# A change to a kernel

A Trainium2 kernel in raw Bass. Each change is traced through the code before it is run; then its result is given, and at the end why.

## The inputs

From the reference program:

~~~python
D_MODEL = 1024
BATCH = 1
SEQ = 512
DEPTH = 2
GRID_W = 64
CTX_LEN = 256
N_EVEN = (DEPTH + 1) // 2
N_ODD = DEPTH // 2
N_MOD = 6
ATT_WIDTH = D_MODEL // 2
HY_WIDTH = D_MODEL - ATT_WIDTH
ATT_V_DIM = 128
ATT_HEADS = ATT_WIDTH // ATT_V_DIM
ATT_QK_DIM = ATT_V_DIM // 2
Q_COLS = ATT_HEADS * 2 * ATT_QK_DIM
K_COLS = ATT_HEADS * 2 * ATT_QK_DIM
V_COLS = ATT_HEADS * ATT_V_DIM
KV_START = Q_COLS
HY_START = Q_COLS + K_COLS + V_COLS
HY_COLS = 3 * HY_WIDTH
IN_COLS = HY_START + HY_COLS
Q_BLOCK = 128
ROPE_BASE = 10000.0
HY_POS_EMB = 33
HY_FILTER_HIDDEN = 64
HY_SHORT_CONV = 3
HY_DECAY_TARGET = 1e-2
HY_FAST_DECAY_PCT = 0.3
HY_SLOW_DECAY_PCT = 1.5
HY_FILTER_STD = 0.005
POOL_WINDOWS = (2, 4, 8, 16)
POOL_GROUPS = len(POOL_WINDOWS)
POOL_GROUP_DIM = D_MODEL // POOL_GROUPS
D_FF = 4 * D_MODEL
NORM_EPS = 1e-6
SUBLN_EPS = 1e-5
LRU_WIDTH = D_MODEL
LRU_BLOCKS = 8
LRU_BLOCK_W = LRU_WIDTH // LRU_BLOCKS
CONV_W = 4
LRU_C = 8.0
MLA_HEADS = 8
QK_NOPE = 128
QK_ROPE = 64
def setup_inputs(seed=0):
    out = dict(first_inputs(seed))
    for name, value in second_inputs(seed + 1).items():
        if name != "x":
            out[name + "_2"] = value
    return out
def setup_inputs(seed=0):
    import zlib
    import numpy as np
    out = dict(_drawn_inputs(seed))
    spreads = {}
    factors = {'norm1_g': 3.292,
     'mix_b_out': 6.543,
     'lam_q1': 7.462,
     'lam_k1': 3.005,
     'lam_q2': 8.0,
     'lam_k2': 6.724,
     'subln_g': 5.003,
     'hy_conv_b': 8.0,
     'hy_pos_b1': 8.0,
     'hy_freq1': 8.0,
     'hy_pos_b2': 7.807,
     'hy_freq2': 8.0,
     'pool_scale': 4.847,
     'conv_b_2': 4.994,
     'lru_ba_2': 47.095,
     'lru_bx_2': 21.934,
     'q_norm_g_2': 8.0,
     'kv_norm_g_2': 8.0,
     'final_norm_g_2': 26.456}
    for name, (base, spread) in spreads.items():
        noise = np.random.default_rng([zlib.crc32(name.encode()), seed]).standard_normal(out[name].shape)
        drawn = base * np.exp(spread * noise) if base else spread * noise
        out[name] = jnp.asarray(drawn.astype(out[name].dtype))
    for name, factor in factors.items():
        out[name] = (out[name] * factor).astype(out[name].dtype)
    return out
~~~

## The kernel

This version passes the check below. Parts that the changes do not touch are left out, as marked.

~~~python
import math
import numpy as np
import concourse.bass as bass
from concourse import mybir
D, T, C = 1024, 512, 256
P = 128
KD = D // P
FF = 4 * D
F2 = -(-8 * D // (3 * 256)) * 256
SLOT = 2048
RING = 3
ADA_COLS = 384
# ... lines 13 to 15 left out
MODS_N = 6 * D // P
# ... lines 17 to 61 left out
def make_stages():
# ... lines 63 to 73 left out
    for (i, s), count in zip(late, (1, 1, 3, 3, 5, 5, 3, 3, 3, 2, 1)):
# ... lines 75 to 77 left out
    for n, first in enumerate((5, 9, 18)):
        section = [(st, s) for st in stages[first:first + 4] for s in range(st.slots)][1:-1]
        for i, (st, s) in enumerate(section):
            at, to = (MODS_N * j // len(section) for j in (i, i + 1))
            st.ada[s] = [(n + 1, m, LATE_N + n * MODS_N + m) for m in range(at, to)]
# ... lines 83 to 88 left out
class Signal:
    def __init__(self, nc, ctx, name, step=1):
        self.sem = ctx.enter_context(nc.semaphore(name))
        self.step, self.raised, self.seen = step, 0, {}
    def next(self, me, n=1):
        self.seen[me.name] = self.seen.get(me.name, 0) + n
        return self.seen[me.name] * self.step
class Engine:
# ... lines 97 to 99 left out
    def count(self, ins, sig):
        sig.raised += 1
        self.last = (sig, sig.raised)
        return ins
# ... lines 104 to 106 left out
def build(nc, a, out):
# ... lines 108 to 112 left out
    with ctx:
# ... lines 114 to 117 left out
        def place(name, shape, dt=f32, at=None):
            size = 4 * int(np.prod(shape[1:]))
            where = cursor[0] if at is None else at
            if at is None:
# ... lines 122 to 127 left out
        xh = place("x_hi", [P, KD, T], f32r, at=first_at)
        taps_sum = place("taps_sum", [P, 4, T], at=first_at + 4 * 4 * T)
# ... lines 130 to 132 left out
        xl = place("x_lo", [P, KD, T], f32r, at=xz_at)
        raw_at = cursor[0]
        raw = place("w_raw", [P, RING, SLOT])
        wl = place("w_lo", [P, RING, SLOT], f32r, at=raw_at)
        wh_at = cursor[0]
        wh = place("w_hi", [P, RING, SLOT], f32r)
        ring_f = place("ring_f32", [P, RING, 4, T], at=wh_at)
# ... lines 140 to 142 left out
        big = place("big", [P, 32, T])
# ... lines 144 to 146 left out
        extra = place("extra", [P, 6, T], at=ada_at)
        staging = place("staging", [P, 2, T])
        rstd = place("rstd", [P, T])
        sq = place("squares", [P, 2, T])
        t1 = place("t1", [P, T])
        ones = place("ones", [P, P])
# ... lines 153 to 162 left out
        gainc = place("gain_ctx", [P, 8])
# ... lines 164 to 171 left out
        hid_h = place("hidden_hi", [P, 16, T], f32r, at=big_at)
        hid_l = place("hidden_lo", [P, 16, T], f32r, at=big_at + 4 * 16 * T)
        ch = place("ctx_hi", [P, KD, C], f32r, at=small_at)
        cz = place("ctx_mod", [P, KD, C], at=small_at + 4 * KD * C)
        cl = place("ctx_lo", [P, KD, C], f32r, at=small_at + 4 * KD * C)
# ... lines 177 to 183 left out
        def B(i, n=T):
            return ps[:, i, 0:n]
# ... lines 186 to 188 left out
        def S(name, step=1):
            if name not in signals:
                signals[name] = Signal(nc, ctx, name, step)
            return signals[name]
# ... lines 193 to 210 left out
        sites = [Site(n, *x) for n, x in enumerate((
# ... lines 212 to 214 left out
        site_of = {x.g0: x for x in sites}
        merged = sites[2]
        x_used, scaled = S("x_used"), S("scaled")
        part_squared, part_hi = S("part_squared"), S("part_hi")
        sum_added = S("sum_added")
# ... lines 220 to 233 left out
        exp_rows = (big[:, 30, :], big[:, 31, :], sq[:, 0, :])
# ... lines 235 to 271 left out
        def _(eng):
# ... lines 273 to 338 left out
            for st in mlp1:
                load_stage(st, 4 if st is mlp1[0] else 0)
# ... lines 341 to 347 left out
            for st in mlp2:
                load_stage(st, 2 if st is mlp2[0] else 0)
            for l in range(2):
# ... lines 351 to 354 left out
                for st in hybrid[l][:4]:
                    load_stage(st, 3 if st is hybrid[l][0] else 0)
# ... lines 357 to 404 left out
        def _(eng):
            me = engines["tensor"]
            me.e = eng
            mm = nc.tensor.matmul
            def banks_free(g):
# ... lines 410 to 412 left out
                elif st.takes:
# ... lines 414 to 416 left out
            def three(o, w_h, w_l, x_h, x_l, first, last):
                mm(o, w_h, x_h, start=first, stop=False)
                mm(o, w_h, x_l, start=False, stop=False)
                return mm(o, w_l, x_h, start=False, stop=last)
            def slot(st, s, x_h, x_l, wait_k=None, x_read=None, order=None):
                g = st.slot0 + s
                r, b = g % 2, g % RING
                eng.wait_ge(w_split.sem, g + 1)
                if g >= 2:
                    banks_free(g - 2)
                if st.name == "v":
                    for o in range(KEYS1 // P):
                        dst = ps[:, 2 * r + (0, 1, 4)[o // 2], (o % 2) * 256:(o % 2) * 256 + 256]
                        for k in range(st.kt):
                            w = slice(k * 256, k * 256 + 256)
                            t = slice(o * P, o * P + P) if o < 4 else slice((o - 4) * P, (o - 3) * P)
                            t_h, t_l = (x_h[:, k, t], x_l[:, k, t]) if o < 4 else (ch[:, k, t], cl[:, k, t])
                            ins = three(dst, t_h, t_l, wh[:, b, w], wl[:, b, w], k == 0, k == st.kt - 1)
                else:
                    order = order or range(st.kt)
                    for k in order:
                        if wait_k:
                            wait_k(k)
                        for m in range(st.mt):
                            w = slice((k * st.mt + m) * P, (k * st.mt + m + 1) * P)
                            ends = (k == order[0], k == order[-1])
                            ins = three(B(2 * r + m), wh[:, b, w], wl[:, b, w], x_h[:, k, :], x_l[:, k, :], *ends)
                            if st.name == "k":
                                ins = three(B(4 + 2 * r + m, C), wh[:, b, w], wl[:, b, w], ch[:, k, :], cl[:, k, :], *ends)
                        if x_read and k < st.kt - 1:
                            ins.then_inc(x_read.sem, 1)
                ins.then_inc(slot_done.sem, 1)
            def next_k(k):
                eng.wait_ge(x_ready.sem, x_ready.next(me))
            def first_ada(n):
                eng.wait_ge(first_loaded[n % ADA_DEEP].sem, 32 * (n // ADA_DEEP + 1))
                for kk in range(KD):
                    q, at = 32 * (kk % 4), kk % 4 * ADA_COLS
                    ins = mm(ps[q:q + 2, n, 0:ADA_COLS], sc2[:, kk, :], first_w[:, n % ADA_DEEP, kk // 4, at:at + ADA_COLS],
                             start=kk < 4, stop=kk >= 4, tile_position=(0, q))
                ins.then_inc(ada_cols.sem, 1)
            def turn(n):
                eng.wait_ge(ada_used.sem, n + 1)
                for t in range(3):
                    ins = mm(ps[:, 6, 8 + 6 * n + 2 * t:10 + 6 * n + 2 * t], first_rows[:, n, t * P:(t + 1) * P],
                             V("group_sum", 0, 2), start=True, stop=True)
# ... lines 463 to 468 stand in the diff
                    ins = mm(B(5), ones[:], first_sum, start=True, stop=True)
                else:
                    ins = mm(B(6), ones[:], t1[:], start=True, stop=True)
                me.count(ins.then_inc(S("ssq_ready").sem, 1), S("ssq_ready"))
            def shift_columns(site):
                eng.wait_ge(S("shift_summed").sem, site.index + 1)
                for o in range(2):
                    ins = mm(ps[:, 4, o:o + 1], shift_acc[:, o * P:(o + 1) * P], ones[:, 0:1], start=True, stop=True)
                ins.then_inc(S("shift_cols").sem, 1)
            def products(st, x_h, x_l, first_waits=True):
                site = site_of.get(st.slot0)
                for s in range(st.slots):
                    if site and s == 0:
                        def next_part(k):
                            if k == 3:
                                row_sums(site)
                            next_k(k)
                        shift_columns(site)
                        slot(st, s, *unscaled(site), next_part, x_used)
                    else:
                        slot(st, s, x_h, x_l, next_k if s == bool(site) and first_waits else None,
                             order=(0, 1, 2, 4, 3, 5, 6, 7) if s == 0 and st is mixed[4] else None)
            def mlp(section):
                for n, st in enumerate(section):
                    if st.kt == KD:
                        products(st, xh, xl, first_waits=n == 0)
                    else:
                        products(st, hid_h, hid_l)
            def first_sum_of(n):
                eng.wait_ge(S("sq_summed").sem, 1 if n == T else 2)
                mm(B(6 if n == T else 7, n), ones[:], first_norms[n][0], start=True, stop=True).then_inc(S("first_summed").sem, 1)
            eng.wait_ge(S("consts_ready").sem, S("consts_ready").next(me))
            me.count(mm(ps[:, 6, 0:2], ones[0:64, :], lamp[0:64, :], start=True, stop=True).then_inc(S("lam_sums").sem, 1), S("lam_sums"))
            eng.wait_ge(S("silu_ready").sem, S("silu_ready").next(me))
            first_ada(0)
            first_sum_of(T)
            first_ada(1)
            first_sum_of(C)
            turn(0)
            for n in range(2, CTX_ADA_N):
# ... lines 509 to 515 left out
            def scores1(n, parts=(0, 1)):
                hd, q = steps1[n]
                for c in parts:
                    eng.wait_ge(S("exp1").sem, max(0, 2 * (n - 1) + c + 1))
                    r = slice(64 * c, 64 * c + 64)
                    mm(ps[:, 2 * c, :], big[r, hd, q * P:(q + 1) * P], KT1[r, hd, 0:T], start=True, stop=True)
                    me.count(mm(ps[:, 2 * c + 1, 0:C], big[r, hd, q * P:(q + 1) * P],
                                           KT1[r, hd, T:KEYS1], start=True, stop=True).then_inc(S("scores1").sem, 1), S("scores1"))
            eng.wait_ge(L("ident_loaded").sem, L("ident_loaded").next(me))
            def values1(hd):
                eng.wait_ge(S("turned1").sem, 4 * hd + 4)
                eng.wait_ge(S("head1").sem, hd)
                for j in range(KEYS1 // P):
                    ins = mm(B(6), big[:, 10 + j, hd * P:(hd + 1) * P], small[:, j, :], start=j == 0, stop=j == 5)
                me.count(ins.then_inc(S("values1").sem, 1), S("values1"))
            def osum1():
                eng.wait_ge(S("osq1").sem, S("osq1").next(me))
                fill_free()
                filled(mm(B(7), ones[:], sq[:, 0, :], start=True, stop=True))
            def fill_free():
                eng.wait_ge(S("fill_read").sem, S("fill_out").raised)
# ... lines 537 to 543 left out
            def filter_layer(n):
                fill_free()
                if n == 0:
                    eng.wait_ge(L("filter_loaded").sem, L("filter_loaded").next(me, 4))
                    for r in range(2):
                        ins = mm(ps[64 * r:64 * r + 64, 7, 0:256], small[0:33, 6, 0:64], small[0:33, 7, r * 256:(r + 1) * 256],
                                 start=True, stop=True, tile_position=(0, 64 * r))
                else:
                    eng.wait_ge(S("sines").sem, 1)
                    for r in range(2):
                        rows = slice(64 * r, 64 * r + 64)
                        ins = mm(ps[rows, 7, 0:256], small[rows, 6, 64:128], hidden1[rows, :],
                                 start=True, stop=True, tile_position=(64 * r, 64 * r))
                filled(ins)
            def taps(t, half):
# ... lines 559 to 563 left out
                filled(mm(B(7), hidden2[rows, t % 2 * P:(t % 2 + 1) * P], filter_w[rows, half, :], start=True, stop=True))
            def spectrum(of, part, f, odd):
# ... lines 566 to 573 left out
                at = 256 * part + f * P
                for t in (2 * odd, 2 * odd + 1):
                    ins = mm(B(7), dft_in[:, t, at:at + P], src[:, t, :], start=t % 2 == 0, stop=t % 2 == 1)
                filled(ins)
            def fill(use):
                if use is None:
# ... lines 580 to 582 left out
                elif use[0] == "tap":
# ... lines 584 to 586 left out
            def back(j):
# ... lines 588 to 591 left out
                    eng.wait_ge(S("turned1").sem, len(steps1))
                for odd in range(2):
                    at = slice(256 * odd, 256 * odd + 256)
                    for i in range(4):
                        f, part = i // 2, i % 2
                        ins = mm(ps[:, 2 + j, at], k_spec[part][2 * f + odd][:, j * P:(j + 1) * P], dft_back[:, i, at],
                                 start=i == 0, stop=i == 3)
                me.count(ins.then_inc(S("conv_out").sem, 1), S("conv_out"))
            eng.wait_ge(staging_used.sem, mixed[3].staged0)
            eng.wait_ge(evacuated.sem, mixed[4].evac0)
            scores1(0)
            eng.wait_ge(S("proj1_ready").sem, S("proj1_ready").next(me))
            for j in range(4):
                turn_u(j)
            for n, (hd, q) in enumerate(steps1):
                if n + 1 < len(steps1):
                    scores1(n + 1, (0,))
                if n == 0:
                    eng.wait_ge(S("u_turned").sem, 4)
                fill(fill_of(n)[0])
                if n + 1 < len(steps1):
                    scores1(n + 1, (1,))
                if hd and q == 0:
                    values1(hd - 1)
                eng.wait_ge(S("weights1").sem, S("weights1").next(me))
                eng.wait_ge(S("turned1").sem, max(0, n))
                for j in range(KEYS1 // P):
                    ins = nc.tensor.transpose(ps[:, 4 + j // 4, (j % 4) * P:(j % 4 + 1) * P],
                                              rows1(n)[:, j * P:(j + 1) * P], ident[:])
                me.count(ins.then_inc(S("turns1").sem, 1), S("turns1"))
                fill(fill_of(n)[1])
                if hd and q == 1:
                    osum1()
            values1(HEADS1 - 1)
            back(0)
            osum1()
            for j in range(1, 4):
                back(j)
            products(mixed[4], xh, xl)
# ... lines 631 to 645 stand in the diff
                eng.wait_ge(L("lru_loaded").sem, L("lru_loaded").next(me))
                gates = [(st, s) for st in hybrid[l][1:4] for s in range(st.slots)]
                for n, (st, s) in enumerate(gates):
                    if n < KD:
                        t, bank = n, 4 + 2 * (n % 2)
                        eng.wait_ge(S("conv_ready").sem, KD * l + t + 1)
                        if t >= 2:
                            eng.wait_ge(S("gates_read").sem, KD * l + t - 1)
                        mm(B(bank), LRU_W[:, t, :], big[:, t, :], start=True, stop=True)
                        mm(B(bank + 1), LRU_W[:, 8 + t, :], big[:, t, :], start=True, stop=True).then_inc(S("gates_out").sem, 1)
                    if n == KD:
                        eng.wait_ge(S("latents_squared").sem, l + 1)
                        for k in range(2):
                            mm(B(4), ones[:], sq[:, k, :], start=k == 0, stop=k == 1)
                        mm(B(5), ones[:], latent2, start=True, stop=True).then_inc(S("latents_summed").sem, 1)
                    slot(st, s, xh, xl)
                eng.wait_ge(S("latents_ready").sem, S("latents_ready").next(me))
                eng.wait_ge(S("mask_ready").sem, 1)
                n0 = steps2 * l
                def proj2(pair, o):
                    if o == 0:
                        eng.wait_ge(L("proj_loaded").sem, L("proj_loaded").next(me, 3))
                    count = 9 * (4 * l + pair) + o
                    if count >= 2:
                        eng.wait_ge(S("proj_evacuated").sem, count - 1)
                    if o < 3:
                        for k in range(2):
                            ins = mm(B(count % 2), w_q[:, k, o * P:(o + 1) * P], big[:, 24 + k, :],
                                     start=k == 0, stop=k == 1)
                    elif o < 5:
                        ins = mm(B(count % 2), w_k[:, (o - 3) * P:(o - 2) * P], big[:, 26, :], start=True, stop=True)
                    else:
                        t = o - 5
                        ins = mm(B(count % 2, 256), big[:, 26, t * P:(t + 1) * P], w_v, start=True, stop=True)
                    me.count(ins.then_inc(S("proj_out").sem, 1), S("proj_out"))
                def scores2(i):
                    n, pair, hd, q = n0 + i, i // 8, i % 8 // 4, i % 4
                    if i % 8 == 0:
                        eng.wait_ge(S("proj_evacuated").sem, 9 * (4 * l + pair) + 5)
                        eng.wait_ge(S("q_rope_ready").sem, 4 * l + pair + 1)
# ... lines 686 to 689 left out
                    mm(dst, qk[hd][:, q * P:keys], qk[3 + hd][:, 0:keys], start=True, stop=False)
                    mm(dst, qk[2][rows, q * P:keys], big[rows, 27, 0:keys], start=False, stop=False)
                    mm(ps[:, 2 + n % 3, q * P:keys], ident_b, causal_b, start=False, stop=True).then_inc(S("scores2").sem, 1)
                def values2(hd):
# ... lines 694 to 698 left out
                    for j in range(4):
                        ins = mm(ps[:, 7, j * P:T], v2[:, j, hd % 2 * P:(hd % 2 + 1) * P], extra[:, j, j * P:T],
# ... lines 701 to 723 left out
                values2(HEADS2 - 1)
                products(hybrid[l][4], xh, xl)
                mlp(hybrid[l][5:])
            row_sums()
        @block.scalar
        def _(eng):
            me = engines["scalar"]
            me.e = eng
            act = nc.scalar.activation
            def first_squares(tiles, n, at, loaded):
                for k, x in enumerate(tiles):
                    if k in loaded:
                        eng.wait_ge(L(loaded[k]).sem, 16)
                    if k >= 3 or at and k:
                        eng.wait_ge(S("sq_added").sem, at + k - 2 if k >= 3 else at)
                    act(sq[:, k % 2, 0:n] if k else first_norms[n][0], x, ACT.Square).then_inc(S("sq_ready").sem, 1)
            def first_scale(n, bank, i):
                eng.wait_ge(S("first_summed").sem, i)
                act(first_norms[n][1], B(bank, n), ACT.Sqrt, bias=eps6, scale=1.0 / D).then_inc(S("first_rooted").sem, 1)
            def row_copy(n):
                eng.wait_ge(ada_cols.sem, n + 1)
                act(first_rows[:, n, :], ps[:, n, 0:ADA_COLS], ACT.Copy).then_inc(ada_used.sem, 1)
            def norm_his(outs, tiles):
                for o, x in zip(outs, tiles):
                    eng.wait_ge(S("y_ready").sem, S("y_ready").next(me))
                    me.count(act(o, x, ACT.Copy).then_inc(S("hi_ready").sem, 1), S("hi_ready"))
                    eng.wait_ge(*me.own())
            def row_sigmoid(n):
                eng.wait_ge(L("row_loaded").sem, 16 * n)
                act(ada_w[:, 0, :], cond_row[:], ACT.Sigmoid).then_inc(S("row_sigmoid").sem, 1)
            def ready_root():
                act(warm[:], eps12[:], ACT.Sqrt)
            def tile_part(m, site=None):
                before = sum_added.seen.get("scalar", 0)
                if site is merged:
                    if m:
                        eng.wait_ge(sum_added.sem, before + 2 * m - 2)
                    act(sq[:, 0, :] if m else first_sum, h[:, m, :], ACT.Square)
                    act(sq[:, 1, :] if m else t1[:], h[:, m, :], ACT.Square,
# ... lines 763 to 769 stand in the diff
                if m == KD - 1:
                    sum_added.next(me, 2 * (KD - 1) if site is merged else KD - 1)
            def root(site=None):
                eng.wait_ge(S("root_used").sem, S("root_ready").raised)
                eng.wait_ge(S("ssq_ready").sem, S("ssq_ready").next(me))
                me.count(act(rstd[:], B(6), ACT.Sqrt, bias=eps12[:] if site is merged else eps6,
                             scale=1.0 / D).then_inc(S("root_ready").sem, 1), S("root_ready"))
                if site is merged:
                    act(first_root, B(5), ACT.Sqrt, bias=eps6, scale=1.0 / D).then_inc(S("first_root").sem, 1)
            def scaled_his(site):
                root(site)
                split_hi(site.g0 + 2)
                shift = mods[:, site.buf, site.col:site.col + KD]
                for k in range(KD):
                    eng.wait_ge(S("y_ready").sem, S("y_ready").next(me))
                    if site.apart:
                        eng.wait_ge(slot_done.sem, site.g0)
                    elif k < KD - 1:
                        eng.wait_ge(x_used.sem, (KD - 1) * site.index + k + 1)
                    else:
                        eng.wait_ge(slot_done.sem, site.g0 + 1)
                    me.count(act(xh[:, k, :], sq[:, k % 2, :], ACT.Identity, bias=shift[:, k:k + 1]).then_inc(S("hi_ready").sem, 1), S("hi_ready"))
                    eng.wait_ge(*me.own())
                eng.wait_ge(scaled.sem, 2 * site.index + 2)
            def split_hi(g):
                st = slots[g][0]
                r = g % RING
                eng.wait_ge(w_loaded[r].sem, 16 * (g // RING + 1))
                act(wh[:, r, 0:st.floats], raw[:, r, 0:st.floats], ACT.Copy).then_inc(w_hi_ready.sem, 1)
            def split_ahead(st, s):
                g = st.slot0 + s + 2
                if g < len(slots) and g not in apart and g - 2 not in site_of:
                    split_hi(g)
            def evacuate(st, s, fn):
                g = st.slot0 + s
                split_ahead(st, s)
                if g not in site_of:
                    eng.wait_ge(slot_done.sem, g + 1)
                for o in range(st.outs):
                    q = st.staged0 + s * st.outs + o
# ... lines 810 to 815 left out
            def lru_in(s, o, r, dst):
                if s == 0:
                    return act(dst, sq[:, o, :], ACT.Identity, bias=shift_out[:, o:o + 1])
                return act(dst, B(2 * r + o), ACT.Copy)
            def angle_sine(st, s):
                if st is mlp1[1] and s in (2, 4):
                    eng.wait_ge(S("angles2").sem, S("angles2").next(me))
                    at = small[:, 5 if s == 2 else 6, :]
                    me.count(act(at, at, ACT.Sin).then_inc(S("sines2").sem, 1), S("sines2"))
            def mlp(section, site=None):
                for st in section:
                    if st is section[-1]:
                        ready_root()
                    for s in range(st.slots):
# ... lines 830 to 832 left out
                        if st is section[-1]:
                            eng.wait_ge(taken.sem, st.taken0 + s + 1)
                            tile_part(s, site)
                        elif st.name == "up":
                            if g not in site_of:
                                eng.wait_ge(slot_done.sem, g + 1)
                            for o in range(2):
                                q = st.staged0 + 2 * s + o
                                eng.wait_ge(staging_used.sem, q - 1)
                                if g in site_of:
                                    ins = act(staging[:, q % 2, :], sq[:, o, :], ACT.Relu, bias=shift_out[:, o:o + 1])
# ... lines 844 to 848 left out
                        elif st.name == "gateup":
                            if g in site_of:
                                ins = act(staging[:, s % 2, :], sq[:, 0, :], ACT.Silu, bias=shift_out[:, 0:1])
# ... lines 852 to 907 left out
            def osq1(hd):
                eng.wait_ge(S("values1").sem, hd + 1)
                me.count(act(sq[:, 0, :], B(6), ACT.Square).then_inc(S("osq1").sem, 1), S("osq1"))
                eng.wait_ge(*me.own())
            def oroot1(hd):
                eng.wait_ge(S("fill_out").sem, fill_at["osum", hd])
                eng.wait_ge(S("root_used").sem, S("root_ready").raised)
# ... lines 915 to 918 left out
            def fill(use):
                if use is None or use[0] in ("angle", "tap"):
# ... lines 921 to 927 left out
                elif of == "u":
# ... lines 929 to 969 left out
            for s in range(mixed[4].slots):
                evacuate(mixed[4], s, lambda s, o, r, dst: act(dst, B(2 * r + o), ident_f, bias=bias_out[:, 2 * s + o:2 * s + o + 1]))
                for m in (2 * s, 2 * s + 1):
                    eng.wait_ge(staging_used.sem, mixed[4].staged0 + m + 1)
                    tile_part(m, sites[0])
            scaled_his(sites[0])
# ... lines 976 to 981 left out
            for n in range(KD):
                eng.wait_ge(S("pool_used").sem, n + 1)
                tile_part(n, sites[1])
            scaled_his(sites[1])
            mlp(mlp2, merged)
            for l in range(2):
                scaled_his(sites[2 + 2 * l])
# ... lines 989 to 1004 left out
                def latent_squares():
                    eng.wait_ge(evacuated.sem, hybrid[l][3].evac0)
                    for k in range(2):
                        act(sq[:, k, :], big[:, 24 + k, :], ACT.Square)
                    act(latent2, big[:, 26, :], ACT.Square).then_inc(S("latents_squared").sem, 1)
                def latent_roots():
                    eng.wait_ge(S("latents_summed").sem, l + 1)
                    eng.wait_ge(S("root_used").sem, S("root_ready").raised)
# ... lines 1013 to 1066 left out
                for s in range(hybrid[l][4].slots):
                    split_ahead(hybrid[l][4], s)
                    for m in (2 * s, 2 * s + 1):
                        eng.wait_ge(taken.sem, hybrid[l][4].taken0 + m + 1)
                        tile_part(m, sites[3 + 2 * l])
                scaled_his(sites[3 + 2 * l])
                mlp(hybrid[l][5:], None if l else sites[4])
            root()
        @block.vector
        def _(eng):
# ... lines 1077 to 1083 left out
            def summed(tiles, n):
                for k in range(tiles):
                    eng.wait_ge(S("sq_ready").sem, S("sq_ready").next(me))
                    if k:
                        sig = S("sq_added")
                        me.count(v.tensor_tensor(first_norms[n][0], first_norms[n][0], sq[:, k % 2, 0:n], ALU.add).then_inc(sig.sem, 1), sig)
                        eng.wait_ge(*me.own())
                me.count(v.tensor_copy(cols[:, 10:11], cols[:, 30:31]).then_inc(S("sq_summed").sem, 1), S("sq_summed"))
            def normed(tiles, n, outs):
                r = first_norms[n][1]
                eng.wait_ge(S("first_rooted").sem, 1 if n == T else 2)
                me.count(v.reciprocal(r, r).then_inc(me.done.sem, 1), me.done)
                eng.wait_ge(*me.own())
                for x, o in zip(tiles, outs):
                    me.count(v.tensor_tensor(o, x, r, ALU.mult).then_inc(me.done.sem, 1), me.done)
                eng.wait_ge(*me.own())
            def modulated(tiles, g, shift, x_h, x_l):
                def low(k):
                    eng.wait_ge(S("hi_ready").sem, S("hi_ready").next(me))
                    me.count(v.tensor_tensor(x_l[k], tiles[k], x_h[k].bitcast(f32), ALU.subtract).then_inc(x_ready.sem, 1), x_ready)
                    eng.wait_ge(*me.own())
                for k, x in enumerate(tiles):
                    me.count(v.tensor_scalar(x, x, g[:, k:k + 1], shift[:, k:k + 1], ALU.mult, ALU.add).then_inc(S("y_ready").sem, 1), S("y_ready"))
                    eng.wait_ge(*me.own())
                    if k >= 1:
                        low(k - 1)
                low(len(tiles) - 1)
            def split_norm(tiles, n, g, shift, x_h, x_l):
                inverse_root(n)
                def los(k):
                    eng.wait_ge(S("hi_ready").sem, S("hi_ready").next(me))
                    me.count(v.scalar_tensor_tensor(x_l[k], sq[:, k % 2, 0:n], shift[:, k:k + 1],
                                                          x_h[k].bitcast(f32), ALU.add, ALU.subtract).then_inc(x_ready.sem, 1), x_ready)
                    eng.wait_ge(*me.own())
                for k, x in enumerate(tiles):
                    ins = v.scalar_tensor_tensor(sq[:, k % 2, 0:n], x, g[:, k:k + 1], rstd[:, 0:n], ALU.mult, ALU.mult)
                    me.count(ins.then_inc(S("y_ready").sem, 1), S("y_ready"))
                    eng.wait_ge(*me.own())
                    if k >= 1:
# ... lines 1123 to 1135 stand in the diff
                    x_h, x_l = unscaled(site)
                    eng.wait_ge(part_hi.sem, part_hi.next(me))
                    me.count(v.scalar_tensor_tensor(x_l[:, m, :], h[:, m, :], gain[:, m:m + 1], x_h[:, m, :].bitcast(f32),
                                                    ALU.mult, ALU.subtract).then_inc(x_ready.sem, 1), x_ready)
                    eng.wait_ge(*me.own())
            def shift_products(site):
                r = site.g0 % RING
                shift = mods[:, site.buf, site.col:site.col + KD]
                eng.wait_ge(w_loaded[r].sem, 16 * (site.g0 // RING + 1))
                for k in range(KD):
                    w = raw[:, r, k * 2 * P:(k + 1) * 2 * P]
                    if k == 0:
                        ins = v.tensor_scalar(shift_acc[:], w, shift[:, 0:1], None, ALU.mult)
                    else:
                        ins = v.scalar_tensor_tensor(shift_acc[:], w, shift[:, k:k + 1], shift_acc[:], ALU.mult, ALU.add)
                    done = S("shift_summed") if k == KD - 1 else me.done
                    me.count(ins.then_inc(done.sem, 1), done)
                    eng.wait_ge(*me.own())
            def scale_tiles(site):
                shift = mods[:, site.buf, site.col:site.col + KD]
                split_norm(h_tiles, T, gain, shift, x_hi, x_lo)
                eng.wait_ge(S("shift_cols").sem, site.index + 1)
                me.count(v.tensor_copy(shift_out[:], ps[:, 4, 0:2]).then_inc(me.done.sem, 1), me.done)
                eng.wait_ge(*me.own())
                split_lo(site.g0 + 2)
                eng.wait_ge(slot_done.sem, site.g0 + 1)
                for o in range(2):
                    me.count(v.tensor_tensor(sq[:, o, :], B(2 * (site.g0 % 2) + o), rstd[:], ALU.mult).then_inc(scaled.sem, 1), scaled)
                    eng.wait_ge(*me.own())
                root_free()
            def root_free():
                me.count(v.tensor_copy(cols[:, 31:32], cols[:, 30:31]).then_inc(S("root_used").sem, 1), S("root_used"))
                eng.wait_ge(*me.own())
            def split(x_h, x_l, x):
                me.count(v.tensor_copy(x_h, x).then_inc(me.done.sem, 1), me.done)
                eng.wait_ge(*me.own())
                me.count(v.tensor_tensor(x_l, x, x_h.bitcast(f32), ALU.subtract).then_inc(x_ready.sem, 1), x_ready)
                eng.wait_ge(*me.own())
            def rope(dst, src, cos, sin, free=None):
                me.count(v.stream_shuffle(t1[:], src, [(j + 16) % 32 for j in range(32)]).then_inc(me.done.sem, 1), me.done)
                eng.wait_ge(*me.own())
                me.count(v.tensor_tensor(sq[:, 1, :], src, cos, ALU.mult).then_inc(me.done.sem, 1), me.done)
# ... lines 1178 to 1180 left out
                ins = v.tensor_tensor(dst, t1[:], sq[:, 1, :], ALU.add)
# ... lines 1182 to 1235 left out
            def rotary2(st, s):
                if st is mlp1[1] and s == 1:
                    eng.wait_ge(L("pos2_loaded").sem, L("pos2_loaded").next(me))
                    me.count(v.tensor_copy(sq[:, 0, :], small[:, 4, :].bitcast(i32)).then_inc(me.done.sem, 1), me.done)
                    eng.wait_ge(*me.own())
                    me.count(v.tensor_scalar(small[:, 7, :], sq[:, 0, :], 0.0, None, ALU.is_equal).then_inc(me.done.sem, 1), me.done)
                    eng.wait_ge(*me.own())
                    me.count(v.tensor_scalar(sq[:, 0, :], sq[:, 0, :], V("inv_freq"), None, ALU.mult).then_inc(me.done.sem, 1), me.done)
                    eng.wait_ge(*me.own())
                    me.count(reduce_angle(small[:, 5, :], sq[:, 0, :], 0.25, t1[:]).then_inc(S("angles2").sem, 1), S("angles2"))
                    eng.wait_ge(*me.own())
                if st is mlp1[1] and s == 3:
                    me.count(reduce_angle(small[:, 6, :], sq[:, 0, :], 0, t1[:]).then_inc(S("angles2").sem, 1), S("angles2"))
                    eng.wait_ge(*me.own())
                if st is mlp1[1] and s == 5:
# ... lines 1251 to 1253 left out
            def mlp(section, gate, next_gain, site=None):
                buf, col = gate
                for st in section:
                    if st is section[-1]:
                        next_gain()
                    for s in range(st.slots):
# ... lines 1260 to 1269 left out
                        elif st.name == "gateup":
                            eng.wait_ge(evacuated.sem, st.evac0 + s + 1)
                            if g in site_of:
                                ins = v.scalar_tensor_tensor(t1[:], sq[:, 1, :], shift_out[:, 1:2], staging[:, s % 2, :],
# ... lines 1274 to 1281 left out
                        else:
# ... lines 1283 to 1286 left out
                            if st is section[-1]:
# ... lines 1288 to 1317 left out
            def gains(dst, scale, g=None):
                if g is None:
# ... lines 1320 to 1326 left out
            me.count(v.memset(ones[:], 1.0).then_inc(me.done.sem, 1), me.done)
# ... lines 1328 to 1406 left out
            gains(gainc[:, :], modc[:, 8:16], V("norm1_g0", 0, 8))
            modulated(ctx_mod, gainc, modc[:, 0:8], [ch[:, k, :] for k in range(KD)], [cl[:, k, :] for k in range(KD)])
# ... lines 1409 to 1429 left out
            def max1(n, parts=(0, 1)):
                for c in parts:
                    at = 2 * (n % 2) + c
                    eng.wait_ge(S("scores1").sem, S("scores1").next(me))
                    me.count(v.reduce_max(negmax[:, at:at + 1], ps[:, 2 * c:2 * c + 2, :].rearrange("p a t -> p (a t)")[:, 0:KEYS1], AX,
# ... lines 1435 to 1456 left out
            def combine1(n):
                at = 2 * (n % 2)
                eng.wait_ge(S("exp1").sem, S("exp1").next(me, 2))
                me.count(v.reciprocal(rsum[:, at:at + 2], sums[:, at:at + 2]).then_inc(me.done.sem, 1), me.done)
                eng.wait_ge(*me.own())
                me.count(v.tensor_tensor(rsum[:, at + 1:at + 2], rsum[:, at + 1:at + 2], neglam, ALU.mult).then_inc(me.done.sem, 1), me.done)
                eng.wait_ge(*me.own())
                me.count(v.tensor_scalar(rows1(n), rows1(n), rsum[:, at:at + 1], None, ALU.mult).then_inc(me.done.sem, 1), me.done)
                eng.wait_ge(*me.own())
                me.count(v.scalar_tensor_tensor(rows1(n), other1, rsum[:, at + 1:at + 2], rows1(n),
# ... lines 1467 to 1483 left out
            def tap_rows(t, half):
# ... lines 1485 to 1487 left out
                to = t1[:] if half else sq[:, 1, :]
                v.tensor_tensor(to, B(7), decay[:, t, :], ALU.mult).then_inc(S("fill_read").sem, 1)
                eng.wait_ge(S("fill_read").sem, fill_at["tap", t, half])
                if half:
# ... lines 1492 to 1494 left out
                    me.count(v.tensor_tensor(taps_sum[:, t, :], sq[:, 1, :], t1[:], ALU.add).then_inc(me.done.sem, 1), me.done)
                    me.count(v.tensor_tensor(taps_diff[:, t, :], sq[:, 1, :], t1[:], ALU.subtract).then_inc(S("taps_used").sem, 1), S("taps_used"))
# ... lines 1497 to 1505 left out
            def product(f, mirror):
# ... lines 1507 to 1510 left out
                me.count(v.tensor_tensor(sq[:, 1, :], us, kr, ALU.mult).then_inc(me.done.sem, 1), me.done)
# ... lines 1512 to 1516 left out
                me.count(v.tensor_tensor(us, us, sq[:, 1, :], ALU.add).then_inc(me.done.sem, 1), me.done)
# ... lines 1518 to 1526 left out
            def fill(use):
                if use and use[0] == "tap":
                    tap_rows(use[1], use[2])
                elif use and use[0] == "angle":
                    filter_angle(use[1])
            combine1(0)
            for n, (hd, q) in enumerate(steps1):
# ... lines 1534 to 1545 left out
                for what in BEHIND.get(n, ()):
                    if what[0] == "sums":
                        filter_sums(what[1], what[2])
                    elif what[0] == "product":
# ... lines 1550 to 1578 left out
            add_out(mixed[4], (0, 16), sites[0])
            scale_tiles(sites[0])
# ... lines 1581 to 1583 left out
                for row in (pads[:, 0, :], pads[:, 3, :]):
                    me.count(v.memset(row, 0.0).then_inc(me.done.sem, 1), me.done)
                eng.wait_ge(*me.own())
            mlp(mlp1, (0, 40), pool_gains)
            eng.wait_ge(ada_read.sem, LATE_N + MODS_N)
            me.count(v.tensor_tensor(gainc[:], mods[:, 1, 16:24], V("pool_scale", 0, 8), ALU.mult).then_inc(me.done.sem, 1), me.done)
            eng.wait_ge(*me.own())
            inverse_root()
            eng.wait_ge(L("pool_loaded").sem, L("pool_loaded").next(me, 2))
            Z = PAD
            def pool_row(k):
                me.count(v.scalar_tensor_tensor(pads[:, 3 * (k % 2), Z:Z + T], h[:, k, :], gain[:, k:k + 1], rstd[:], ALU.mult, ALU.mult).then_inc(S("pool_scaled").sem, 1), S("pool_scaled"))
                eng.wait_ge(*me.own())
            pool_row(0)
            for k in range(KD):
                g = k // 2
                row = pads[:, 3 * (k % 2), :]
                if k + 1 < KD:
                    pool_row(k + 1)
                eng.wait_ge(S("pool_shifted").sem, k + 1)
                cur, nxt, half = row, 1, 0
                lo, hi = 1 - Z, T + Z
                for w in POOL[:g + 1]:
                    d = w // 4
                    dst = pads[:, nxt, :]
                    if w == 2:
                        me.count(v.tensor_tensor(dst[:, 1:T + 2 * Z], cur[:, 0:T + 2 * Z - 1], cur[:, 1:T + 2 * Z], ALU.add).then_inc(me.done.sem, 1), me.done)
                        eng.wait_ge(*me.own())
                        edge = (1, T + 2 * Z)
                    else:
                        lo, hi = edge[0] + d, edge[1] - d
                        me.count(v.tensor_tensor(dst[:, lo:hi], cur[:, lo - d:hi - d], cur[:, lo + d:hi + d], ALU.add).then_inc(me.done.sem, 1), me.done)
                        eng.wait_ge(*me.own())
                        edge = (lo, hi)
                    cur, nxt = dst, 3 - nxt
                me.count(v.tensor_tensor(t1[:], cur[:, Z:Z + T], big[:, 8 + g, :], ALU.mult).then_inc(me.done.sem, 1), me.done)
                eng.wait_ge(*me.own())
                me.count(v.tensor_tensor(big[:, k, :], t1[:], row[:, Z:Z + T], ALU.subtract).then_inc(S("pooled").sem, 1), S("pooled"))
                eng.wait_ge(*me.own())
            root_free()
# ... lines 1624 to 1630 stand in the diff
                    part_sum(n - 1, sites[1])
            part_sum(KD - 1, sites[1])
            scale_tiles(sites[1])
            def merged_gains():
                eng.wait_ge(ada_read.sem, LATE_N + MODS_N + 16)
                gains(gain[:, :], mods[:, 0, 8:16], V("final_g", 0, 8))
            def last_gains():
                pass
            mlp(mlp2, (1, 40), merged_gains, merged)
            for l in range(2):
                eng.wait_ge(ada_read.sem, LATE_N + (2 + l) * MODS_N)
                scale_tiles(sites[2 + 2 * l])
                for s in range(4):
                    for o in range(2):
                        j = 2 * s + o
                        dst = big[:, j, :]
                        def conv4(x, q):
                            w = lambda n: V("cw%d" % l, 8 * n + j)
                            me.count(v.tensor_scalar(dst, x, w(3), V("cb%d" % l, j), ALU.mult, ALU.add).then_inc(me.done.sem, 1), me.done)
                            eng.wait_ge(*me.own())
                            me.count(v.scalar_tensor_tensor(dst[:, 1:T], x[:, 0:T - 1], w(2), dst[:, 1:T], ALU.mult, ALU.add).then_inc(me.done.sem, 1), me.done)
                            eng.wait_ge(*me.own())
                            me.count(v.scalar_tensor_tensor(dst[:, 2:T], x[:, 0:T - 2], w(1), dst[:, 2:T], ALU.mult, ALU.add).then_inc(me.done.sem, 1), me.done)
                            eng.wait_ge(*me.own())
                            used(v.scalar_tensor_tensor(dst[:, 3:T], x[:, 0:T - 3], w(0), dst[:, 3:T], ALU.mult, ALU.add), q, wait=True)
                            me.count(v.tensor_copy(cols[:, 28:29], cols[:, 30:31]).then_inc(S("conv_ready").sem, 1), S("conv_ready"))
                            eng.wait_ge(*me.own())
                        staged(hybrid[l][0], s, o, conv4)
                decay_of = lambda t: big[:, 31, :] if t % 2 == 0 else extra[:, 0, :]
                def lru_a(t):
                    eng.wait_ge(S("tanh_ready").sem, KD * l + t + 1)
                    r = tanh_of[t % 2]
                    me.count(v.tensor_scalar(t1[:], r, 1.0, None, ALU.add).then_inc(me.done.sem, 1), me.done)
                    eng.wait_ge(*me.own())
                    me.count(v.reciprocal(t1[:], t1[:]).then_inc(me.done.sem, 1), me.done)
                    eng.wait_ge(*me.own())
                    me.count(v.scalar_tensor_tensor(extra[:, 3, :], r, 2.0, t1[:], ALU.mult, ALU.mult).then_inc(S("tanh_used").sem, 1), S("tanh_used"))
                    eng.wait_ge(*me.own())
                    me.count(v.tensor_tensor(extra[:, 3, :], extra[:, 3, :], small[:, 7, :], ALU.max).then_inc(me.done.sem, 1), me.done)
# ... lines 1670 to 1753 left out
                add_out2(hybrid[l][4], l, sites[3 + 2 * l])
                scale_tiles(sites[3 + 2 * l])
# ... lines 1756 to 1758 left out
                mlp(hybrid[l][5:], (l, 40), last_gains if l else lru_gains, None if l else sites[4])
# ... lines 1760 to 1859 left out
        .reshape(2, P, 384) for q in range(4)]) for n in range(2)]))
# ... lines 1861 to 1876 left out
~~~

## The check

Each version is built for the chip and then run in the instruction-level simulator with its race detector on. The run must end, and the outputs must be finite and agree with the reference within bounds. A version can fail by a data race, a semaphore race, a deadlock, NaN or inf, wrong values, a read of memory that it has not written, or a refusal by the build. The simulator fills memory that was never written with NaN and refuses most reads of bytes that still belong to an earlier tile.

## Change 1, to the kernel above

~~~diff
--- before.py
+++ after.py
@@ -463,6 +463,8 @@
                 return ins
             def row_sums(site=None):
                 eng.wait_ge(sum_added.sem, sum_added.next(me, 2 * (KD - 1) if site is merged else KD - 1))
+                if site is sites[1]:
+                    return
                 if site is merged:
                     mm(B(6), ones[:], t1[:], start=True, stop=False)
                     mm(B(6), eps_ones[:], first_sum, start=False, stop=True)
@@ -631,15 +633,26 @@
             mlp(mlp1)
             row_sums()
             eng.wait_ge(L("pool_loaded").sem, L("pool_loaded").next(me, 2))
+            def pool_square(n):
+                eng.wait_ge(part_squared.sem, KD * 2 + n + 1)
+                ins = mm(B(6), ones[:], sq[:, n % 2, :] if n else t1[:], start=n == 0, stop=n == KD - 1)
+                if n < KD - 1:
+                    me.count(ins.then_inc(sum_added.sem, 1), sum_added)
+                else:
+                    me.count(ins.then_inc(S("ssq_ready").sem, 1), S("ssq_ready"))
             for n in range(KD):
                 g, m = n // 2, n % 2
                 eng.wait_ge(S("pooled").sem, 2 * g + 2)
                 eng.wait_ge(S("pool_used").sem, max(0, n - 1))
                 for k in range(2):
                     at = (2 * g + k) * 256 + m * P
-                    ins = mm(B(5 + n % 2), big[:, 12 + at // T, at % T:at % T + P], big[:, 2 * g + k, :],
+                    ins = mm(B(4 + n % 2), big[:, 12 + at // T, at % T:at % T + P], big[:, 2 * g + k, :],
                              start=k == 0, stop=k == 1)
                 me.count(ins.then_inc(S("pool_out").sem, 1), S("pool_out"))
+                if n >= 2:
+                    pool_square(n - 2)
+            pool_square(KD - 2)
+            pool_square(KD - 1)
             mlp(mlp2)
             for l in range(2):
                 products(hybrid[l][0], xh, xl)
@@ -763,7 +776,7 @@
                         scale=V("final_g", m)).then_inc(part_squared.sem, 1)
                 else:
                     if m >= 3:
-                        eng.wait_ge(sum_added.sem, before + m - 2)
+                        eng.wait_ge(sum_added.sem, before + (m - 1 if site is sites[1] else m - 2))
                     act(sq[:, m % 2, :] if m else t1[:], h[:, m, :], ACT.Square).then_inc(part_squared.sem, 1)
                 if site:
                     act(unscaled(site)[0][:, m, :], h[:, m, :], ACT.Copy, scale=gain[:, m:m + 1]).then_inc(part_hi.sem, 1)
@@ -1123,13 +1136,15 @@
                         los(k - 1)
                 los(len(tiles) - 1)
             def part_sum(m, site=None):
-                eng.wait_ge(part_squared.sem, part_squared.next(me))
+                squared = part_squared.next(me)
+                if site is not sites[1]:
+                    eng.wait_ge(part_squared.sem, squared)
                 if m and site is merged:
                     me.count(v.tensor_tensor(first_sum, first_sum, sq[:, 0, :], ALU.add).then_inc(sum_added.sem, 1), sum_added)
                     eng.wait_ge(*me.own())
                     me.count(v.tensor_tensor(t1[:], t1[:], sq[:, 1, :], ALU.add).then_inc(sum_added.sem, 1), sum_added)
                     eng.wait_ge(*me.own())
-                elif m:
+                elif m and site is not sites[1]:
                     me.count(v.tensor_tensor(t1[:], t1[:], sq[:, m % 2, :], ALU.add).then_inc(sum_added.sem, 1), sum_added)
                     eng.wait_ge(*me.own())
                 if site:
@@ -1624,7 +1639,7 @@
             gains(gain[:, :], mods[:, 1, 32:40], V("norm2_g1", 0, 8))
             for n in range(KD):
                 eng.wait_ge(S("pool_out").sem, S("pool_out").next(me))
-                me.count(v.scalar_tensor_tensor(h[:, n, :], B(5 + n % 2), gainc[:, n:n + 1], h[:, n, :],
+                me.count(v.scalar_tensor_tensor(h[:, n, :], B(4 + n % 2), gainc[:, n:n + 1], h[:, n, :],
                                                              ALU.mult, ALU.add).then_inc(S("pool_used").sem, 1), S("pool_used"))
                 eng.wait_ge(*me.own())
                 if n:
~~~

### Trace

1. Hunks in order.
- `row_sums`: for `sites[1]` it keeps the wait on `sum_added` and returns before any matmul.
- Tensor pool loop: adds `pool_square(n)`, an accumulation into `B(6)` from `t1` or `sq[:, n % 2, :]`. It waits on `part_squared`, counts `sum_added` seven times and `ssq_ready` once. Pool outputs move from banks 5/6 to banks 4/5.
- Scalar `tile_part`: for `sites[1]` the wait becomes `before + m - 1`.
- Vector `part_sum`: for `sites[1]` the `part_squared` wait and the `t1` addition with its `sum_added` increment go away.
- Vector pool loop: reads `B(4 + n % 2)`.

2. Which runtime values does `part_squared` take? `tile_part` raises it once per tile: 8 for `sites[0]`, 8 at the end of `mlp1`, then `sites[1]`. Tensor waits for `KD * 2 + n + 1`, that is 17 at n=0, 20 at n=3 and 24 at n=7. These are the squares of tiles 0, 3 and 7, so the constant is right.

3. Is a square buffer overwritten too early? Tile 1 writes `sq[:, 1]`, tile 2 writes `sq[:, 0]`, and tile 3 writes `sq[:, 1]` again. Tile 3 needs `pool_square(1)`, whose increment is the second, and the new wait is `before + 2`. Tile 7 waits for `before + 6`, the increment of `pool_square(5)`. The old `m - 2` would have been one short, since tile 0 now produces an increment as well. The changed line closes this.

4. Is `t1` safe? Scalar writes it at m=0 after `pool_used` reaches 1, which vector raises after all its pooling work on `t1`. Tensor reads it in `pool_square(0)`. A later vector write follows `scale_tiles(sites[1])`, whose root comes after `ssq_ready` from `pool_square(7)`. Ordered.

5. Bank 6. The previous sum there came from `row_sums()` after `mlp1`, and `root()` on scalar reads it before the pool tiles. `pool_square(0)` waits for 17 on `part_squared`, raised after `pool_used`, which vector reaches only after consuming that root. Start is set at n=0 and stop at n=7, and no other pool matmul uses bank 6 now. The Trainium skill's PSUM page says a first matmul clears the bits of its own bank and quadrants, so groups in banks 4 and 5 do not disturb it.

6. Bank 4. `shift_columns(sites[0])` wrote it, and vector copied it in `scale_tiles(sites[0])`, long before `pooled` lets pool step 0 run. After the loop, `shift_columns(sites[1])` writes it again. Vector's read of `B(4)` at n=6 is behind `pool_used` 7. `pool_square(7)` waits for tile 7's square, which waits for `pool_used` 8. That line orders the read before the write. Reuse inside the loop keeps the wait `max(0, n - 1)`: n=2 waits for 1, the read of n=0.

7. Does the runtime chain inside the pool loop close on itself? At tensor n=2, `pool_square(0)` needs tile 0's square, which needs `pool_used` 1, from `pool_out` 1 already issued. At n=5, `pool_square(3)` needs tile 3's square: `pool_used` 4 and the increment of `pool_square(1)`, issued at n=3. The last two calls need `pool_used` 7 and 8, both from issued outputs. Vector's `part_sum(n - 1)` needs `part_hi` of tile n-1, hence at most `pool_square(n - 3)`. No cycle here.

8. The dropped `part_squared` wait on vector: for `sites[1]` vector still waits on `part_hi`, raised by the scalar instruction after the square, and no longer touches `sq` or `t1` there. The value from `part_squared.next(me)` is still advanced, so later counts stay aligned.

9. How many runtime increments does `sum_added` get? `sites[0]` 7, `mlp1` 7, then 7 by tensor. Tensor's kept wait in `row_sums(sites[1])` asks for 21, which matches. Scalar's `seen` advances by 7 as well. Runtime totals agree with the earlier version.

10. Do the build-time counts agree too? `Engine.count` executes `sig.raised += 1` and `self.last = (sig, sig.raised)`. `raised` belongs to the Signal, not to the engine. In the code before the change, the printed `sum_added` counts are all in vector's `part_sum`, so vector's n-th count equals the n-th runtime increment. Now tensor counts it also. The bodies are Python functions that emit whole programs, with tensor's printed first, then scalar's, then vector's. Tensor's body uses its state at emission, as in `eng.wait_ge(S("fill_read").sem, S("fill_out").raised)`.

11. Run that by hand. Emitting the tensor body calls `pool_square(0)` to `pool_square(6)`, seven counts, leaving `sum_added.raised` at 7. The vector body is emitted afterwards. Its first addition for `sites[0]` is the `elif` branch at m=1, where `sites[0]` passes the new condition: `me.count(v.tensor_tensor(t1[:], t1[:], sq[:, m % 2, :], ALU.add).then_inc(sum_added.sem, 1), sum_added)`. It sets `last` to `(sum_added, 8)`. The next line is `eng.wait_ge(*me.own())`. The body of `own` is left out, but `last` holds just that signal and count, and the call unpacks into a semaphore and a threshold. So vector waits for `sum_added` at 8.

12. What is the semaphore at that point? Vector's addition is the first increment in the whole run, so it is 1. The other seven can come only from tensor's `pool_square`. Tensor reaches those after `products(mixed[4], ...)`, `mlp(mlp1)` and `row_sums()`. The last of these waits for 14 on `sum_added`, of which vector must supply the additions. `pool_square(0)` also waits for `part_squared` 17. Vector stands at its first addition, so none of these can happen. Scalar's tile 4 also waits for `before + 2` and stops. The threshold of 8 is never met.

13. Could another emission order rescue it? With vector emitted before tensor, vector's merged additions would be counted from 15 while the runtime value already stands at 21. Those own-waits would pass early and stop protecting the chained additions. The printed order is tensor first, which gives the hang. `ssq_ready` has no such trouble: its counts are all in tensor's body.

14. Weighing. Operands are legal: f32 SBUF inputs to matmul and full banks of PSUM out. Buffers, banks and the runtime arithmetic hold up. The fault is the shared `raised` counter: a second engine counts `sum_added`, which lifts vector's completion threshold seven above anything reachable. It is met at vector's first addition on `sum_added`, on every schedule, before the pool section runs. The forecast is a deadlock, with the hidden body of `own` the only remaining doubt.

Verdict before the run: it deadlocks (chance of passing: 6 in 100).

### Result

The version deadlocked.

~~~text
DeadlockException: Deadlock detected!
simulate(): machine quiescent with 7 timeline(s) still parked — deadlock:
  Core 0: PE waits for DVE, DVE waits for PE.
  Core 0: PE is stuck at I-2501 (EventSemaphore, just before kernel.py:418): w_split (Sem104) is 15 and must be >= 16. DVE I-15705 (TensorTensor, kernel.py:1219) would add 1, but comes 3 instructions after I-15701, where DVE is stuck; 176 more instructions would add to it.
  Core 0: DVE is stuck at I-15701 (EventSemaphore, just before kernel.py:1153): sum_added (Sem124) is 1 and must be >= 8. PE I-4219 (Matmult, kernel.py:638) would add 1, but comes 1630 instructions after I-2501, where PE is stuck; 61 more instructions would add to it.
  Core 0: SP is stuck at I-170 (DMACopy, kernel.py:287): slot_done (Sem107) is 15 and must be >= 16. PE I-2549 (Matmult, kernel.py:420) would add 1, but comes 48 instructions after I-2501, where PE is stuck; 176 more instructions would add to it.
  Core 0: PL is stuck at I-661 (DMACopy, kernel.py:390): ada_read (Sem119) is 30 and must be >= 31. DVE I-19760 (ISA, kernel.py:1248) would add 1, but comes 102 instructions after I-15701, where DVE is stuck; 143 more instructions would add to it.
  Core 0: ACT is stuck at I-12608 (Activation, kernel.py:780): staging_used (Sem109) is 38 and must be >= 39. DVE I-15707 (TensorScalarPtr, kernel.py:1312) would add 1, but comes 4 instructions after I-15701, where DVE is stuck; 85 more instructions would add to it.
~~~

## Trying a fix

Steps 10 to 12 found it. DVE stands before line 1153, its first own-wait, with `sum_added` at 1 of 8; PE's line 640, the count in `pool_square`, supplied the extra seven. PE's `w_split` 15 of 16 follows. The repair gives tensor's sums their own signal and realigns every `sum_added` reader.

~~~diff
--- before.py
+++ after.py
@@ -463,7 +463,7 @@
                 return ins
             def row_sums(site=None):
-                eng.wait_ge(sum_added.sem, sum_added.next(me, 2 * (KD - 1) if site is merged else KD - 1))
                 if site is sites[1]:
                     return
+                eng.wait_ge(sum_added.sem, sum_added.next(me, 2 * (KD - 1) if site is merged else KD - 1))
                 if site is merged:
                     mm(B(6), ones[:], t1[:], start=True, stop=False)
@@ -638,5 +638,5 @@
                 ins = mm(B(6), ones[:], sq[:, n % 2, :] if n else t1[:], start=n == 0, stop=n == KD - 1)
                 if n < KD - 1:
-                    me.count(ins.then_inc(sum_added.sem, 1), sum_added)
+                    me.count(ins.then_inc(S("pool_summed").sem, 1), S("pool_summed"))
                 else:
                     me.count(ins.then_inc(S("ssq_ready").sem, 1), S("ssq_ready"))
@@ -777,9 +777,12 @@
                 else:
                     if m >= 3:
-                        eng.wait_ge(sum_added.sem, before + (m - 1 if site is sites[1] else m - 2))
+                        if site is sites[1]:
+                            eng.wait_ge(S("pool_summed").sem, m - 1)
+                        else:
+                            eng.wait_ge(sum_added.sem, before + m - 2)
                     act(sq[:, m % 2, :] if m else t1[:], h[:, m, :], ACT.Square).then_inc(part_squared.sem, 1)
                 if site:
                     act(unscaled(site)[0][:, m, :], h[:, m, :], ACT.Copy, scale=gain[:, m:m + 1]).then_inc(part_hi.sem, 1)
-                if m == KD - 1:
+                if m == KD - 1 and site is not sites[1]:
                     sum_added.next(me, 2 * (KD - 1) if site is merged else KD - 1)
             def root(site=None):
~~~

Only vector now raises `sum_added`, so its first own-wait asks for 1. Tensor and scalar both skip seven for `sites[1]`, reaching 14 before the merged site and 28 after it, as vector does. Scalar's tile m waits for `pool_summed` m - 1, which `pool_square(m - 2)` supplies. The remaining risk is a left-out reader of `sum_added`, or a bank or buffer conflict in the pool section that the early deadlock hid. Both look less likely than a pass. Chance of passing: 85 in 100.

The patched version passed the check.

The pass confirms the cure: the whole program ends without a race or deadlock. It was not run on a chip. Nothing is given up and no order beyond the change's is added, at the price of one more semaphore; no hunk was tested alone. "its first own-wait", in cause and forecast, is false: vector waits on `me.own()` earlier with `me.done`. This is its first on `sum_added`. No other printed place needs mending.

## Why change 1 failed

An `own()` wait takes the build-time `raised` of its signal at the last count as its threshold, and is right where that equals the run-time value that the counted instruction brings about. A higher threshold needs increments from elsewhere and deadlocks where these need the waiting engine to go on, as here; a lower one can pass before the counted instruction has completed. The rule comes from `Engine.count`, and the message bears it out. Before the change vector alone counted `sum_added`, in one program order, which kept the two equal. A chip would hang too (not run): the threshold is in the program, and the Trainium skill's page on debugging hangs names unsatisfiable semaphore waits as a cause.

The trace in hindsight. Steps 10 to 12 decided it. One detail in step 12 is false: "Scalar's tile 4 also waits for `before + 2` and stops". The message has ACT held earlier, on `staging_used`, 38 against 39, not on `sum_added`. The hidden body of `own` was a stated doubt; the message's "must be >= 8" settles that it returns the shared count. The pass of the patched version shows no fault in the bank 4 move or the bank 6 accumulation, which it keeps, and the threshold `m - 1` of step 3 holds on the new signal. Step 13's alternative emission order remains not run.

To carry over. When an increment of a counted semaphore moves to another engine, or one is added there, recount both the run-time value and the build-time `raised` in emission order, for every wait taken from `own()` before and after the moved part.
